# A change to a kernel

A Trainium2 kernel in raw Bass. Each change is traced through the code before it is run; then its result is given, and at the end why.

## The inputs

From the reference program:

~~~python
D_MODEL = 1024
BATCH = 1
SEQ = 256
DEPTH = 2
CHUNK = 64
Q_BLOCK = 128
EPS = 1e-6
NEG_INF = -1e30
GM_WIDTH = 512
GM_GROUPS = 4
GM_CH = GM_WIDTH // GM_GROUPS
GM_SPAN = 128
MLA_HEADS = 4
MLA_Q_RANK = 256
MLA_KV_RANK = 128
MLA_NOPE = 128
MLA_ROPE = 64
MLA_V = 128
ROPE_THETA = 10000.0
DIFF_HEADS = 4
DIFF_HEAD = 64
DIFF_V = 2 * DIFF_HEAD
REL_BUCKETS = 32
REL_MAX_DIST = 128
N_BRANCH = 3
BRANCH_WIDTH = 512
FFN_DENSE = 2816
N_EXPERTS = 8
TOP_K = 2
FFN_EXPERT = 3584
N_DENSE = (DEPTH + 1) // 2
N_MOE = DEPTH // 2
A_COLS = 2 * GM_WIDTH
C_Q_COLS = DIFF_HEADS * 2 * DIFF_HEAD
C_K_COLS = DIFF_HEADS * 2 * DIFF_HEAD
C_V_COLS = DIFF_HEADS * DIFF_V
IN_SIZES = (A_COLS, MLA_Q_RANK, MLA_KV_RANK, MLA_ROPE, C_Q_COLS, C_K_COLS, C_V_COLS)
IN_SPLITS = tuple(int(v) for v in np.cumsum(IN_SIZES)[:-1])
IN_WIDTH = int(sum(IN_SIZES))
kernel_name = 'hybrid_gmlp_mla_diffattn_moe_encoder'
~~~

The reference program's inputs, by name, type and shape:

~~~text
x: float32 [1, 256, 1024]
g_mix: float32 [2, 1024]
w_in: float32 [2, 1024, 3008]
gm_ln_g: float32 [2, 512]
gm_ln_b: float32 [2, 512]
gm_w_s: float32 [2, 4, 128, 128]
gm_b_s: float32 [2, 4, 128]
mla_g_cq: float32 [2, 256]
mla_g_ckv: float32 [2, 128]
mla_w_uq: float32 [2, 256, 768]
mla_w_ukv: float32 [2, 128, 1024]
diff_lq1: float32 [2, 64]
diff_lk1: float32 [2, 64]
diff_lq2: float32 [2, 64]
diff_lk2: float32 [2, 64]
diff_g_sub: float32 [2, 128]
rel_bias: float32 [32, 4]
w_gate: float32 [2, 3, 1024, 1024]
b_gate: float32 [2, 3, 1024]
w_branch: float32 [2, 3, 512, 1024]
w_o: float32 [2, 1024, 1024]
g_ffn: float32 [2, 1024]
ffn_w1: float32 [1, 1024, 2816]
ffn_w3: float32 [1, 1024, 2816]
ffn_w2: float32 [1, 2816, 1024]
moe_router: float32 [1, 1024, 8]
moe_w1: float32 [1, 8, 1024, 3584]
moe_w3: float32 [1, 8, 1024, 3584]
moe_w2: float32 [1, 8, 3584, 1024]
g_final: float32 [1024]
~~~

## The kernel

This version passes the check below. Parts that the changes do not touch are left out, as marked.

~~~python
import math
from contextlib import ExitStack
import concourse.bass as bass
from concourse import mybir
F32 = mybir.dt.float32
F32R = mybir.dt.float32r
I32 = mybir.dt.int32
ALU = mybir.AluOpType
ACT = mybir.ActivationFunctionType
AX = mybir.AxisListType
P = 128
TOKENS, D, DEPTH = 256, 1024, 2
NB = TOKENS // P
KD = D // P
EPS = 1e-6
MASKED = -1e30
CHUNK = 64
HEADS = 4
GM = 512
QR, KVR, NOPE, ROPE, VD = 256, 128, 128, 64, 128
HD = 64
QC = NOPE + ROPE
CW = QR + KVR + ROPE
FD, FE, NE = 2816, 3584, 8
MLA_SCALE = float(NOPE + ROPE) ** -0.5
DIFF_SCALE = float(HD) ** -0.5
BUCKETS, MAX_DIST = 32, 128
SCORE = P + TOKENS
SLOT = P
EXTRA = 2 * TOKENS // (SLOT + 1)
SLOTS = NE + EXTRA
MORE = -(-TOKENS // SLOT) - 1
NM = NE * MORE
FC = 512
STEPS = FE // FC
UNITS = 6 * STEPS
RING, EHI = 14, 3
# ... lines 38 to 42 left out
R_MIX = 0
R_FFN = R_MIX + DEPTH * KD
R_BG = R_FFN + DEPTH * KD
R_CQ = R_BG + DEPTH * 3 * KD
R_CKV = R_CQ + DEPTH * 2
R_SUB = R_CKV + DEPTH
R_BS = R_SUB + DEPTH
ROWS = R_BS + DEPTH * 4
T_ID = 0
T_TRI = T_ID + P
T_IOTA = T_TRI + P
T_LOW = T_IOTA + SLOT
T_THR = T_LOW + NE * NE
T_EID = T_THR + NM
T_TRIM = T_EID + NM
T_IDX = T_TRIM + NM * NM
T_COS = T_IDX + EXTRA
T_SIN = T_COS + NB * ROPE // 2
T_W = T_SIN + NB * ROPE // 2
MIX_UNITS = 34
G_DQ, G_DK, G_C, G_DV, G_V, G_U = range(6)
G_GATES = [6, 7, 8, 9, 10, 13]
G_BRS = [11, 12, 14, 15, 16, 17]
G_O = 18
MIX_GROUPS = 20
BR_READS = [(1, 1), (0, 1), (0, 2), (1, 2), (0, 3), (1, 3)]
RAW, HI = 4, 3
FSTEPS = -(-FD // 512)
FFN_UNITS = 6 * FSTEPS
LAYER0_UNITS = MIX_UNITS + FFN_UNITS
def group_units(g):
    if g >= G_O:
        return [MIX_UNITS - 4 + g - G_O, MIX_UNITS - 2 + g - G_O]
    first = sum(1 if i in G_BRS else 2 for i in range(g))
    return [first] if g in G_BRS else [first, first + 1]
def last_unit(g):
    return group_units(g)[-1]
MIX_USES = (
# ... lines 81 to 88 left out
USES = (
# ... lines 90 to 93 left out
def nth_use(key):
    at = [k for k, _ in USES].index(key)
    bank = USES[at][1]
    return bank, sum(b == bank for _, b in USES[:at + 1])
def lambda_init(layer):
    return 0.8 - 0.6 * math.exp(-0.3 * layer)
def encoder(nc, ins, out):
    ctx = ExitStack()
    with ctx:
        arena_bytes = 212480
        base = -(-nc.sbuf_base // 32) * 32
        ctx.enter_context(nc.sbuf_tensor("arena", [P, arena_bytes // 4], F32))
        def at(name, offset, shape, dtype=F32):
            size = 4
            for n in shape[1:]:
                size *= n
            assert offset + size <= arena_bytes, name
            return nc.alloc_sbuf_tensor_at(name, shape, dtype, offset=base + offset)
        place = [0]
        def keep(name, shape, dtype=F32):
            size = 4
            for n in shape[1:]:
                size *= n
            t = at(name, place[0], shape, dtype)
            place[0] += -(-size // 32) * 32
            return t
        X = keep("X", [P, NB, D])
# ... lines 121 to 124 left out
        tab = keep("tab", [P, T_W])
# ... lines 126 to 143 left out
        def w(name, offset, shape, dtype=F32):
            return at(name, work + offset, shape, dtype)
# ... lines 146 to 208 left out
        E_GATES, E_MERGED = 7, 3
# ... lines 210 to 220 left out
        GT = w("GT", o + 10240, [SLOT, NB, P])
# ... lines 222 to 252 left out
        big = [ctx.enter_context(nc.psum_tensor(f"big{i}", [P, 2, 512], F32)) for i in range(2)]
        small = ctx.enter_context(nc.psum_tensor("small", [P, 4, 512], F32))
        def sem(name):
            return ctx.enter_context(nc.semaphore(name))
# ... lines 257 to 275 left out
        x_ready = sem("x_ready")
# ... lines 277 to 316 left out
        fh_ready = sem("fh_ready")
# ... lines 318 to 353 left out
        skew = nc.dram_tensor("skew", [P, HEADS * (2 * TOKENS - 1)], F32, kind="Internal")
# ... lines 355 to 373 left out
        def ffn_width(f):
            return min(512, FD - 512 * f)
        def ffn_unit(f, m):
            wd = ffn_width(f)
            if m < 4:
                src = ins["ffn_w1" if m < 2 else "ffn_w3"]
                src = src[0, 512 * (m % 2):512 * (m % 2) + 512, 512 * f:512 * f + wd]
            else:
                src = ins["ffn_w2"][0, 512 * f:512 * f + wd, 512 * (m - 4):512 * (m - 4) + 512]
            return src.rearrange("(k p) n -> p k n", p=P)
# ... lines 384 to 391 left out
        NU = len(units)
        def expert_step(n):
            if n < 4:
                return 0, n // 2, n % 2
            if n >= UNITS - 2:
                return STEPS - 1, 2, n % 2
            f, m = (n - 4) // 6 + 1, (n - 4) % 6
            return (f, m // 2, m % 2) if m < 4 else (f - 1, 2, m % 2)
        HIDDEN = [6 * f + 3 if f else 5 for f in range(STEPS)]
        TURNED = [min(6 * f + 5, UNITS - 2) if f else 7 for f in range(STEPS)]
        W1_END = [6 * f - 1 if f else 1 for f in range(STEPS)]
        W3_END = [6 * f + 1 if f else 3 for f in range(STEPS)]
        def ffn_base(f):
            return MIX_UNITS + (6 * f - 2 if f else 0)
        def group_end(l, g):
            return l * LAYER0_UNITS + last_unit(g) + 1
        def bc(ap, axis, shape):
            return ap.unsqueeze(axis).to_broadcast(shape)
        ROW_LOADS = (
# ... lines 411 to 420 left out
        def _(sp):
            for b in range(NB):
                sp.dma_start(X[:, b, :], ins["x"][0, b * P:(b + 1) * P, :]).then_inc(x_in, 16)
            sp.dma_start(tab[:, :], ins["table"]).then_inc(rows_in, 16)
            for r0, src in ROW_LOADS:
                sp.dma_start(prow[r0:r0 + src.shape[0], :], src).then_inc(rows_in, 16)
# ... lines 427 to 431 left out
            def expert_unit(e, n):
                f, m, j = expert_step(n)
                if m < 2:
                    src = ins[("moe_w1", "moe_w3")[m]][0, bass.ds(e, 1), 512 * j:512 * j + 512, FC * f:FC * f + FC]
                else:
                    src = ins["moe_w2"][0, bass.ds(e, 1), FC * f:FC * f + FC, 512 * j:512 * j + 512]
                return src.rearrange("e (k p) n -> p (e k) n", p=P)
            def load_expert(s, e, first=False):
                for n in range(UNITS):
                    if not first or n >= RING:
                        sp.wait_ge(eunit_done, UNITS * s + (n - RING + 1))
                    elif n == 0:
                        sp.wait_ge(merged_ready, 4 * DEPTH)
                    elif n == E_GATES:
                        sp.wait_ge(mlo_ready, 2 * DEPTH)
                    elif n == E_GATES + E_MERGED:
                        sp.wait_ge(unit_done, NU)
                    sp.dma_start(eraw[n % RING][:, :, :], expert_unit(e, n)).then_inc(eraw_in[n % RING], 16)
# ... lines 450 to 465 left out
            def middle_weights(l):
                row = ins["gm_ln_g"][l:l + 1, :].to_broadcast([P, GM])
                pool.dma_start(lng[:, :], row).then_inc(mix_in, 16)
                row = ins["gm_ln_b"][l:l + 1, :].to_broadcast([P, GM])
                pool.dma_start(lnb[:, :], row).then_inc(mix_in, 16)
                pool.dma_start(wuq[:, :, :], ins["mla_w_uq"][l].rearrange("(k p) n -> p k n", p=P)).then_inc(mix_in, 16)
                pool.dma_start(wukv[:, :], ins["mla_w_ukv"][l]).then_inc(mix_in, 16)
                pool.dma_start(wsr[:, :, :], ins["gm_w_s"][l].rearrange("g p q -> p g q")).then_inc(mix_in, 16)
# ... lines 474 to 495 left out
        FIRST_LOADS = 2 + 4
        MIX_LOADS = 5
        BLOCK_COLS = ((0, P), (P, TOKENS))
        EARLY = EHI
        def gather_bank(s, i):
            return 2 if isinstance(s, int) and s == 0 and i == 1 else 3
        def flat2(ap):
            return ap.rearrange("p a n -> p (a n)")
        @block.scalar
        def _(act):
            split = [0]
            def split_to(n):
                while split[0] <= min(n, NU - 1):
                    u = split[0]
                    _, kt, cols = units[u]
                    act.wait_ge(raw_in[u % RAW], 16 * (u // RAW + 1))
                    if u >= HI:
                        act.wait_ge(unit_done, u - HI + 1)
                    act.activation(whi[u % HI][:, 0:kt, 0:cols], raw[u % RAW][:, 0:kt, 0:cols],
                                   ACT.Copy).then_inc(hi_ready, 1)
                    split[0] += 1
            def norm_stats(n, ready=None, count=0):
                act.activation(warm[:, n:n + 1], eps[:, :], ACT.Sqrt)
                for half in range(2):
                    for b in range(NB):
                        if n == 0 and half == 0:
                            act.wait_ge(x_in, 16 * NB)
                        elif n:
                            act.wait_ge(ready, count + 2 * half + b + 1)
                        part = slice(512 * half, 512 * half + 512)
                        i = act.activation(xn[:, b, part], X[:, b, part], ACT.Square,
# ... lines 527 to 529 left out
                act.activation(nsd[:, n, :], nvar[:, n, :], ACT.Sqrt, scale=1.0 / D, bias=eps[:, :]).then_inc(sd_ready, 1)
            def norm(n, gain, ready=None, count=0):
                norm_stats(n, ready, count)
                act.wait_ge(rs_ready, n + 1)
                act.activation(xn[:, 1, :], X[:, 1, :], ACT.Copy, scale=nrs[:, n, 1:2]).then_inc(xn_ready[1], 1)
                if n == 0:
                    split_to(0)
                    act.wait_ge(pcol_ready, 1)
                for k in range(KD):
                    q, j = k // 2, k % 2
                    act.wait_ge(norm_turned, 4 * n + q + 1)
                    act.activation(hhi[:, k, :], big[q // 2][:, q % 2, 256 * j:256 * j + 256], ACT.Copy,
                                   scale=pcol[:, gain + k:gain + k + 1]).then_inc(norm_hi, 1)
            def copy_small(l, use, dst, cols=512):
                bank, n = nth_use((l, use))
                act.wait_ge(filled[bank], n)
                act.activation(dst, small[:, bank, 0:cols], ACT.Copy).then_inc(freed[bank], 1)
            def round_small(l, use, dst, ready, scale=1.0):
                bank, n = nth_use((l, use))
                act.wait_ge(filled[bank], n)
                act.activation(dst, small[:, bank, :], ACT.Copy, scale=scale).then_inc(ready, 1)
            def gate(l, i):
                n, half = divmod(i, 2)
                g = G_GATES[i]
                act.wait_ge(unit_done, group_end(l, g))
                for t in range(4):
                    k = 4 * half + t
                    c = (l * 3 + n) * KD + k
                    a = act.activation(gates[n][:, k, :], big[g % 2][:, t // 2, 256 * (t % 2):256 * (t % 2) + 256],
                                       ACT.Tanh, bias=bgh[:, c:c + 1], scale=0.5)
                a.then_inc(gate_done[g % 2], 1)
            def mixer(l):
# ... lines 562 to 567 left out
                act.wait_ge(unit_done, group_end(l, G_DQ))
                act.activation(flat2(qdT[:, :, :]), flat2(big[0][:, :, :]), ACT.Copy).then_inc(qd_ready, 1)
                split_to(u0 + 8)
                act.wait_ge(unit_done, group_end(l, G_C))
                act.activation(csb[:, :, :], big[0][:, :, 0:CW], ACT.Copy).then_inc(c_ready, 1)
                if l == 0:
                    act.wait_ge(dots_ready, 1)
# ... lines 575 to 580 left out
                for b in range(NB):
                    i = act.activation(vsb[:, b, :], big[0][:, b, :], ACT.Gelu_apprx_tanh,
                                       accum_out=st[:, 0, b:b + 1])
                i.then_inc(gelu_v, 1)
                split_to(u0 + 14)
                act.wait_ge(unit_done, group_end(l, G_U))
                act.activation(usb[:, :, :], big[1][:, :, :], ACT.Gelu_apprx_tanh).then_inc(gelu_u, 1)
                copy_small(l, "QN0", flat2(qnT[:, 0:2, :]))
                copy_small(l, "QN1", flat2(qnT[:, 2:4, :]))
# ... lines 590 to 651 left out
                split_to(u0 + 27)
                round_small(l, "DT0", flat2(bhi[2][:, 0:2, :]), bh_ready[2], gsub[:, l:l + 1])
                round_small(l, "DT1", flat2(bhi[2][:, 2:4, :]), bh_ready[2], gsub[:, l:l + 1])
                gate(l, 5)
                for half in range(2):
# ... lines 657 to 661 left out
            def dense():
                norm(1, R_FFN, x_ready, 0)
                for f in range(FSTEPS):
                    b = ffn_base(f)
                    nt = ffn_width(f) // P
                    n = nt * TOKENS
                    split_to(b + 4)
                    act.wait_ge(unit_done, b + 2)
                    act.activation(flat2(fsil[:, 0:nt, :]), flat2(big[0][:, :, :])[:, 0:n], ACT.Silu).then_inc(fsil_ready, 1)
                    split_to(b + 6)
                    act.wait_ge(fh_ready, f + 1)
                    act.activation(fhi[f % 2][:, 0:nt, :], fh[:, 0:nt, :], ACT.Copy).then_inc(fhi_ready, 1)
                split_to(LAYER0_UNITS)
# ... lines 675 to 681 left out
            def unit_hi(s, n):
                act.wait_ge(eraw_in[n % RING], 16 * (UNITS // RING * s + n // RING + 1))
                if not (isinstance(s, int) and s == 0 and n < EHI):
                    act.wait_ge(eunit_done, UNITS * s + (n - EHI + 1))
                act.activation(ehi[n % EHI][:, :, :], eraw[n % RING][:, :, :], ACT.Copy).then_inc(ehi_ready, 1)
            def gathered(s, i):
                act.wait_ge(gather_done, 2 * s + i + 1)
                act.activation(flat2(hehi[:, 4 * i:4 * i + 4, :]), small[:, gather_bank(s, i), :],
                               ACT.Copy).then_inc(hehi_ready, 1)
            def outputs(s):
                act.wait_ge(eunit_done, UNITS * s + UNITS)
                act.activation(ysb[:, :], flat2(small[0:SLOT, 0:2, :]), ACT.Copy).then_inc(y_ready, 1)
            def slot(s, first=False):
                for n in range(UNITS):
# ... lines 696 to 699 left out
                    if n % 6 == 3:
                        f = n // 6
                        act.wait_ge(eunit_done, UNITS * s + W1_END[f] + 1)
                        act.activation(hid[f % 2][:, :], big[0][0:SLOT, f % 2, :], ACT.Silu).then_inc(sil_done, 1)
                    if n == UNITS - 2:
                        gathered(s + 1, 0)
# ... lines 706 to 717 left out
            for i in range(2):
                gathered(0, i)
            slot(0, first=True)
            act.wait_ge(routed, 1)
            last = act.value_load(metai[0:1, EXTRA:EXTRA + 1], min_val=NE - 1, max_val=SLOTS - 1)
# ... lines 723 to 731 left out
        def _(dve):
            steps = [0]
            def own(ins):
                steps[0] += 1
                ins.then_inc(dve_step, 1)
                dve.wait_ge(dve_step, steps[0])
            split = [0]
            def split_to(n):
                while split[0] <= min(n, NU - 1):
                    u = split[0]
                    _, kt, cols = units[u]
                    dve.wait_ge(hi_ready, u + 1)
                    dve.tensor_tensor(wlo[u % RAW][:, 0:kt, 0:cols], raw[u % RAW][:, 0:kt, 0:cols],
                                      whi[u % HI][:, 0:kt, 0:cols].bitcast(F32), ALU.subtract).then_inc(lo_ready, 1)
                    split[0] += 1
            def norm(n, gain=None):
                dve.wait_ge(ss_ready, n + 1)
                dve.tensor_tensor(nvar[:, n, :], nss[:, n, 0, :], nss[:, n, 1, :], ALU.add).then_inc(var_ready, 1)
                dve.wait_ge(sd_ready, n + 1)
                dve.reciprocal(nrs[:, n, :], nsd[:, n, :]).then_inc(rs_ready, 1)
                dve.wait_ge(rs_ready, n + 1)
                if gain is None:
                    return
                dve.tensor_scalar(xn[:, 0, :], X[:, 0, :], nrs[:, n, 0:1], None, ALU.mult).then_inc(xn_ready[0], 1)
                if n == 0:
                    split_to(0)
                for k in range(KD):
                    q, j = k // 2, k % 2
                    if not j:
                        dve.wait_ge(norm_hi, KD * n + k + 2)
                    i = dve.scalar_tensor_tensor(
                        hlo[:, k, :], big[q // 2][:, q % 2, 256 * j:256 * j + 256], pcol[:, gain + k:gain + k + 1],
                        hhi[:, k, :].bitcast(F32), ALU.mult, ALU.subtract)
                    if k % 4 == 3:
                        i.then_inc(pair_free[q // 2], 1)
            def wait_filled(l, use):
                bank, n = nth_use((l, use))
                dve.wait_ge(filled[bank], n)
                return bank
            def rest_small(l, use, dst, hi, hi_sem, hi_count, scale=1.0):
                bank = wait_filled(l, use)
                dve.wait_ge(hi_sem, hi_count)
                dve.scalar_tensor_tensor(dst, small[:, bank, :], scale, hi.bitcast(F32), ALU.mult,
                                         ALU.subtract).then_inc(freed[bank], 1)
            def negated_max(scores, dst, c, keys):
                return dve.tensor_reduce(dst, scores[:, :, c:c + keys], AX.X, ALU.max, negate=True)
            def rope(x1, x2, cos, sin, t1, t2, out1, out2):
                dve.tensor_tensor(t1, x1, cos, ALU.mult)
                own(dve.tensor_tensor(t2, x2, sin, ALU.mult))
                own(dve.tensor_tensor(out1, t1, t2, ALU.subtract))
                dve.tensor_tensor(t1, x2, cos, ALU.mult)
                own(dve.tensor_tensor(t2, x1, sin, ALU.mult))
                return dve.tensor_tensor(out2, t1, t2, ALU.add)
            HR = ROPE // 2
            cos = tab[:, T_COS:T_COS + NB * HR].rearrange("p (b r) -> p b r", b=NB)
            sin = tab[:, T_SIN:T_SIN + NB * HR].rearrange("p (b r) -> p b r", b=NB)
            def diff_scores(l, j):
                for i in range(4 * j, 4 * j + 4):
                    bank = wait_filled(l, f"D{i}")
                    dve.scalar_tensor_tensor(sd[:, i, :], small[:, bank, 0:SCORE], DIFF_SCALE, bmask[:, i // 2, :],
                                             ALU.mult, ALU.add).then_inc(freed[bank], 1)
                dve.wait_ge(freed[3], nth_use((l, f"D{4 * j + 3}"))[1])
                m = st[:, 10 + j, :].rearrange("p (i b) -> p i b", b=2)
                negated_max(sd[:, 4 * j:4 * j + 4, :], m[:, :, 0], 0, P)
                negated_max(sd[:, 4 * j:4 * j + 4, :], m[:, :, 1], P, TOKENS).then_inc(dmax_ready, 1)
            def mixer(l):
# ... lines 798 to 814 left out
                dve.wait_ge(unit_done, group_end(l, G_DK))
                dve.tensor_copy(flat2(kdT[:, :, :]), flat2(big[1][:, :, :])).then_inc(kd_ready, 1)
                split_to(u0 + 8)
                if l == 0:
# ... lines 819 to 834 left out
                dve.wait_ge(unit_done, group_end(l, G_DV))
                dve.tensor_copy(dv[:, :, :], big[1][:, :, :]).then_inc(dv_ready, 1)
                dve.wait_ge(csd_ready, l + 1)
                own(dve.reciprocal(st[:, 3, 0:4], st[:, 2, 0:4]))
# ... lines 839 to 926 left out
                def values(j):
                    bank = wait_filled(l, f"AV{j}")
                    dve.tensor_copy(od[:, 2 * j:2 * j + 2, :, :].rearrange("p h b n -> p (h b n)"),
                                    small[:, bank, :]).then_inc(freed[bank], 1)
                def branch(i):
# ... lines 932 to 941 left out
                    if i > 2:
                        dve.wait_ge(merged_ready, 4 * l + i - 2)
                    dve.scalar_tensor_tensor(flat2(dst), flat2(gates[n][:, part, :]), 1.0, flat2(big[pr][:, :, :]),
                                             ALU.add, ALU.mult).then_inc(br_read[pr], 1)
                    if n:
# ... lines 947 to 965 left out
                for j in range(2):
                    rest_small(l, f"DT{j}", flat2(blo[2][:, 2 * j:2 * j + 2, :]), flat2(bhi[2][:, 2 * j:2 * j + 2, :]),
                               bh_ready[2], 2 * l + j + 1, gsub[:, l:l + 1])
                for i in range(2, 6):
# ... lines 970 to 985 left out
                for g in (G_O, G_O + 1):
                    dve.wait_ge(unit_done, group_end(l, g))
                    for b in range(NB):
                        part = X[:, b, 512 * (g - G_O):512 * (g - G_O) + 512]
                        dve.tensor_tensor(part, part, big[g % 2][:, b, :], ALU.add).then_inc(x_ready, 1)
            def dense():
                norm(1, R_FFN)
                for f in range(FSTEPS):
                    b = ffn_base(f)
                    nt = ffn_width(f) // P
                    n = nt * TOKENS
                    split_to(b + 4)
                    split_to(b + 5)
                    dve.wait_ge(unit_done, b + 4)
                    dve.wait_ge(fsil_ready, f + 1)
                    dve.tensor_tensor(flat2(fh[:, 0:nt, :]), flat2(fsil[:, 0:nt, :]), flat2(big[1][:, :, :])[:, 0:n],
                                      ALU.mult).then_inc(fh_ready, 1)
                    split_to(b + 6)
                    dve.wait_ge(fhi_ready, f + 1)
                    dve.tensor_tensor(flo[f % 2][:, 0:nt, :], fh[:, 0:nt, :], fhi[f % 2][:, 0:nt, :].bitcast(F32),
                                      ALU.subtract).then_inc(flo_ready, 1)
                split_to(LAYER0_UNITS)
                for half in range(2):
                    dve.wait_ge(unit_done, LAYER0_UNITS - 1 + half)
                    for b in range(NB):
                        part = X[:, b, 512 * half:512 * half + 512]
                        dve.tensor_tensor(part, part, small[:, 2 * b + half, :], ALU.add).then_inc(x_ready, 1)
# ... lines 1013 to 1017 left out
            dve.wait_ge(pcol_turned, 1)
            own(dve.tensor_copy(pcol[:, :], big[0][:, 0, 0:ROWS]))
            for i in range(DEPTH):
                dve.tensor_scalar(gsub[:, i:i + 1], pcol[:, R_SUB + i:R_SUB + i + 1], 1.0 - lambda_init(i), None, ALU.mult)
# ... lines 1022 to 1026 left out
            def unit_lo(s, n):
                dve.wait_ge(ehi_ready, UNITS * s + n + 1)
                dve.tensor_tensor(elo[n % RING][:, :, :], eraw[n % RING][:, :, :],
                                  ehi[n % EHI][:, :, :].bitcast(F32), ALU.subtract).then_inc(elo_ready, 1)
# ... lines 1031 to 1034 left out
            own(dve.tensor_copy(lg[:, :, :], small[:, 1, 0:NB * NE].rearrange("p (b e) -> p b e", b=NB)))
            low = bc(tab[:, T_LOW:T_LOW + NE * NE].rearrange("p (e f) -> p e f", e=NE), 1, [P, NB, NE, NE])
            mine = bc(lg[:, :, :], 3, [P, NB, NE, NE])
            other = bc(lg[:, :, :], 2, [P, NB, NE, NE])
# ... lines 1039 to 1044 left out
            dve.tensor_scalar(sel[:, :, :], rank[:, :, :], 2.0, None, ALU.is_lt).then_inc(sel_ready, 1)
            dve.tensor_reduce(lmax[:, :], lg[:, :, :], AX.X, ALU.max, negate=True).then_inc(lmax_ready, 1)
            dve.wait_ge(pos_done, 1)
            places = small[:, 1, 0:NB * NE].rearrange("p (b e) -> p b e", b=NB)
            own(dve.scalar_tensor_tensor(pos[:, :, :], places, 1.0, sel[:, :, :], ALU.add, ALU.mult))
            own(dve.tensor_scalar(qS[:, :, 0:NE], pos[:, :, :], -1.0, None, ALU.add))
            iota = tab[:, T_IOTA:T_IOTA + SLOT]
            def picked(s):
                for b in range(NB):
                    i = dve.tensor_scalar(Gm[:, b, :], iota, qS[:, b, bass.ds(s, 1)], None, ALU.is_equal)
                i.then_inc(g_ready, 1)
            def gated(s):
                for b in range(NB):
                    i = dve.tensor_scalar(Gg[:, b, :], iota, qS[:, b, bass.ds(s, 1)], gS[:, b, bass.ds(s, 1)],
                                          ALU.is_equal, ALU.mult)
                i.then_inc(gg_ready, 1)
            def gathered(s, i):
                dve.wait_ge(hehi_ready, 2 * s + i + 1)
                dve.tensor_tensor(flat2(helo[:, 4 * i:4 * i + 4, :]), small[:, gather_bank(s, i), :],
                                  flat2(hehi[:, 4 * i:4 * i + 4, :]).bitcast(F32), ALU.subtract).then_inc(he_ready, 1)
            def gate_values():
                dve.wait_ge(lexp_ready, 1)
                dve.wait_ge(sel_ready, 1)
                own(dve.tensor_tensor(ex[:, :, :], ex[:, :, :], sel[:, :, :], ALU.mult))
                own(dve.tensor_reduce(lsum[:, :], ex[:, :, :], AX.X, ALU.add))
                own(dve.reciprocal(lrec[:, :], lsum[:, :]))
                for b in range(NB):
                    i = dve.tensor_scalar(gS[:, b, 0:NE], ex[:, b, :], lrec[:, b:b + 1], None, ALU.mult)
                own(i)
                gated(0)
            thr = tab[:, T_THR:T_THR + NM].rearrange("p (e r) -> p e r", r=MORE)
            def extra_slots():
                dve.wait_ge(counts_read, 1)
                own(dve.tensor_tensor(need[:, :].rearrange("p (e r) -> p e r", r=MORE), bc(rank[:, 0, :], 2, [P, NE, MORE]),
                                      thr, ALU.is_gt))
                own(dve.tensor_tensor(mm[:, :, :], tab[:, T_TRIM:T_TRIM + NM * NM].rearrange("p (m n) -> p m n", n=NM),
                                      bc(need[:, :], 1, [P, NM, NM]), ALU.mult))
                own(dve.tensor_reduce(idx[:, :], mm[:, :, :], AX.X, ALU.add))
                for i in range(EXTRA):
                    d = dve.scalar_tensor_tensor(pick[:, i, :], idx[:, :], float(i), need[:, :], ALU.is_equal, ALU.mult)
                own(d)
                own(dve.tensor_tensor(tmp[:, :, :], pick[:, :, :], bc(tab[:, T_EID:T_EID + NM], 1, [P, EXTRA, NM]), ALU.mult))
                own(dve.tensor_reduce(meta[:, 0:EXTRA], tmp[:, :, :], AX.X, ALU.add))
                own(dve.tensor_reduce(meta[:, EXTRA:EXTRA + 1], need[:, :], AX.X, ALU.add))
                own(dve.tensor_scalar(meta[:, EXTRA:EXTRA + 1], meta[:, EXTRA:EXTRA + 1], float(NE - 1), None, ALU.add))
            def extra_places():
                for b in range(NB):
                    qm1 = bc(flat2(qm[:, :, :]), 1, [P, EXTRA, NM])
                    own(dve.tensor_tensor(qm[:, :, :], bc(qS[:, b, 0:NE], 2, [P, NE, MORE]), thr, ALU.subtract))
                    own(dve.tensor_tensor(tmp[:, :, :], pick[:, :, :], qm1, ALU.mult))
                    own(dve.tensor_reduce(qS[:, b, NE:SLOTS], tmp[:, :, :], AX.X, ALU.add))
                    own(dve.tensor_copy(qm[:, :, :], bc(gS[:, b, 0:NE], 2, [P, NE, MORE])))
                    own(dve.tensor_tensor(tmp[:, :, :], pick[:, :, :], qm1, ALU.mult))
                    own(dve.tensor_reduce(gS[:, b, NE:SLOTS], tmp[:, :, :], AX.X, ALU.add))
                dve.tensor_copy(metai[:, 0:EXTRA + 1], meta[:, 0:EXTRA + 1]).then_inc(routed, 1)
# ... lines 1100 to 1106 left out
            def spread_add(s, i):
                dve.wait_ge(spread_done, 4 * s + i + 1)
                part = X[:, i // 2, 512 * (i % 2):512 * (i % 2) + 512]
                dve.tensor_tensor(part, part, small[:, 3, :], ALU.add).then_inc(spread_added, 1)
            def slot(s, first=False):
                for n in range(UNITS):
# ... lines 1113 to 1122 left out
                    if n in HIDDEN:
                        f = HIDDEN.index(n)
                        dve.wait_ge(eunit_done, UNITS * s + W3_END[f] + 1)
                        dve.wait_ge(sil_done, STEPS * s + f + 1)
                        dve.tensor_tensor(hid[f % 2][:, :], hid[f % 2][:, :], big[1][0:SLOT, f % 2, :],
                                          ALU.mult).then_inc(act_done, 1)
                    if n == 20:
# ... lines 1130 to 1141 left out
                gathered(s + 1, 1)
            slot(0, first=True)
            dve.wait_ge(routed, 1)
            last = dve.value_load(metai[0:1, EXTRA:EXTRA + 1], min_val=NE - 1, max_val=SLOTS - 1)
            with dve.Fori(1, last + 1) as s:
                slot(s)
            for i in range(4):
                half, b = divmod(i, 2)
                dve.wait_ge(spread_done, 4 * last + i + 1)
                part = X[:, b, 512 * half:512 * half + 512]
                dve.tensor_tensor(part, part, big[half][:, b, :], ALU.add).then_inc(spread_added, 1)
            norm(4)
            dve.wait_ge(fin_in, 16)
# ... lines 1155 to 1158 left out
        def _(pe):
            ident = tab[:, T_ID:T_ID + P]
            def mm3(o, sh, sl, mh, ml, start, stop, **kw):
                pe.matmul(o, sh, mh, start=start, stop=False, **kw)
                pe.matmul(o, sh, ml, start=False, stop=False, **kw)
                return pe.matmul(o, sl, mh, start=False, stop=stop, **kw)
            def token_unit(u, outs, ahi, alo, k0, first, last):
                _, kt, cols = units[u]
                pe.wait_ge(lo_ready, u + 1)
                for b in range(NB):
                    for k in range(kt):
                        i = mm3(outs[b][:, 0:cols], ahi[:, k0 + k, b * P:b * P + P], alo[:, k0 + k, b * P:b * P + P],
                                whi[u % HI][:, k, 0:cols], wlo[u % RAW][:, k, 0:cols],
                                first and k == 0, last and k == kt - 1)
                i.then_inc(unit_done, 1)
            def feature_unit(u, pr, ahi, alo, k0, first, last):
                _, kt, cols = units[u]
                pe.wait_ge(lo_ready, u + 1)
                for n in range(cols // P):
                    for k in range(kt):
                        i = mm3(big[pr][:, n // 2, 256 * (n % 2):256 * (n % 2) + 256],
                                whi[u % HI][:, k, n * P:n * P + P], wlo[u % RAW][:, k, n * P:n * P + P],
                                ahi[:, k0 + k, :], alo[:, k0 + k, :],
                                first and k == 0 and n % 2 == 0, last and k == kt - 1, skip_group_check=True)
                i.then_inc(unit_done, 1)
            def features(l, g, ready=None, count=0, after=None):
                for j in range(2):
                    if j and after is not None:
                        after()
                    if ready is not None:
                        pe.wait_ge(ready[j], count)
                    feature_unit(l * LAYER0_UNITS + last_unit(g) - 1 + j, g % 2, hhi, hlo, 4 * j, j == 0, j == 1)
            def tokens(l, g):
                for j in range(2):
                    token_unit(l * LAYER0_UNITS + last_unit(g) - 1 + j, [big[g % 2][:, b, :] for b in range(NB)],
                               hhi, hlo, 4 * j, j == 0, j == 1)
            def branch(l, i):
                feature_unit(l * LAYER0_UNITS + last_unit(G_BRS[i]), G_BRS[i] % 2, bhi[i // 2], blo[i // 2], 0, True, True)
            def turn(o, src, n=P):
                return pe.transpose(o, src, ident[0:n, 0:n])
            def take(l, use):
                bank, n = nth_use((l, use))
                if n > 1:
                    pe.wait_ge(freed[bank], n - 1)
                return bank
            def wait_out(l, *uses):
                for use in uses:
                    bank, n = nth_use((l, use))
                    pe.wait_ge(freed[bank], n)
            def norm(n):
                for k in range(KD):
                    q, j = k // 2, k % 2
                    for b in range(NB):
                        if k == 0:
                            pe.wait_ge(xn_ready[b], n + 1)
                        i = turn(big[q // 2][:, q % 2, 256 * j + P * b:256 * j + P * b + P], xn[:, b, k * P:k * P + P])
                    if j:
                        i.then_inc(norm_turned, 1)
            def probs_turn(l, use, src):
                bank = take(l, use)
                for c in range(3):
                    i = turn(small[:, bank, c * P:c * P + P], src[:, c * P:c * P + P])
                i.then_inc(filled[bank], 1)
            PIECES = ((0, 0, 0), (1, 0, 1), (1, 1, 2))
            def turn_six(l, use, srcs):
                bank = take(l, use)
                for c, src in enumerate(srcs):
                    i = turn(small[:, bank, c * P:c * P + P], src)
                i.then_inc(filled[bank], 1)
            def diff_products(l, j):
                for i in range(4 * j, 4 * j + 4):
                    bank, h, r = take(l, f"D{i}"), i // 2, HD * (i % 2)
                    for b, (c, keys) in enumerate(BLOCK_COLS):
                        m = pe.matmul(small[:, bank, c:c + keys], qdT[r:r + HD, h, b * P:b * P + P],
                                      kdT[r:r + HD, h, 0:keys], start=True, stop=True)
                    m.then_inc(filled[bank], 1)
            def diff_values(l, j):
                bank = take(l, f"AV{j}")
                for hh in range(2):
                    h = 2 * j + hh
                    wait_out(l, f"AT{h}")
                    for b, kb, c in PIECES:
                        col = (2 * hh + b) * P
                        m = pe.matmul(small[:, bank, col:col + P], pt[h][:, c * P:c * P + P],
                                      dv[:, kb, h * P:h * P + P], start=kb == 0, stop=kb == b)
                m.then_inc(filled[bank], 1)
            def mla_values(l, j):
                bank = take(l, f"PV{j}")
                for hh in range(2):
                    h = 2 * j + hh
                    wait_out(l, f"PT{h}")
                    for b, kb, c in PIECES:
                        col = (2 * hh + b) * P
                        m = pe.matmul(small[:, bank, col:col + P], vM[:, kb, h * P:h * P + P],
                                      pt[h][:, c * P:c * P + P], start=kb == 0, stop=kb == b)
                m.then_inc(filled[bank], 1)
            def mixer(l):
                norm(2 * l)
                features(l, G_DQ, pair_free, 2 * l + 1)
                if l == 0:
                    pe.wait_ge(rb4_ready, 1)
                    for h in range(HEADS):
                        bank = take("init", f"TV{h}")
                        pe.matmul(small[:, bank, 0:2 * TOKENS - 1], rb4[:, h, :], onehot[:, :], start=True,
                                  stop=True).then_inc(filled[bank], 1)
                features(l, G_DK)
                pe.wait_ge(qd_ready, l + 1)
# ... lines 1266 to 1297 left out
                for j in range(2):
                    bank = take(l, f"KT{j}")
                    for hh in range(2):
                        c = (2 * j + hh) * (NOPE + VD)
                        m = pe.matmul(small[:, bank, 256 * hh:256 * hh + 256], wukv[:, c:c + NOPE], ckvnT[:, :],
                                      start=True, stop=True)
                    m.then_inc(filled[bank], 1)
                wv = wukv[:, :].rearrange("p (h c) -> p h c", h=HEADS)[:, :, NOPE:NOPE + VD]
                for b in range(NB):
                    bank = take(l, f"V{b}")
                    pe.matmul(small[:, bank, :], ckvnT[:, b * P:b * P + P], wv, start=True, stop=True).then_inc(filled[bank], 1)
                pe.wait_ge(gelu_u, l + 1)
                features(l, G_GATES[1])
# ... lines 1311 to 1314 left out
                for b in range(NB):
                    bank = take(l, f"SP{b}")
                    for g in range(4):
                        m = pe.matmul(small[:, bank, g * P:g * P + P], wsT[:, g, :], vsb[:, b, g * P:g * P + P],
                                      start=True, stop=True)
                    m.then_inc(filled[bank], 1)
                pe.wait_ge(gate_done[0], 3 * l + 1)
                features(l, G_GATES[2])
                wait_out(l, "QN0", "QN1", "KT0", "KT1", "QT")
                for h in range(HEADS):
                    bank, r = take(l, f"M{h}"), ROPE * (h % 2)
                    for b, (c, keys) in enumerate(BLOCK_COLS):
                        pe.matmul(small[:, bank, c:c + keys], qnT[:, h, b * P:b * P + P], kT[:, h, 0:keys],
                                  start=True, stop=False)
                        m = pe.matmul(small[:, bank, c:c + keys], qrT[r:r + ROPE, h // 2, b * P:b * P + P],
                                      krT[r:r + ROPE, 0:keys], start=False, stop=True)
                    m.then_inc(filled[bank], 1)
                pe.wait_ge(gate_done[1], 3 * l + 1)
# ... lines 1333 to 1360 left out
                for j in range(2):
                    turn_six(l, f"DT{j}", [od[:, h, b, :] for h in (2 * j, 2 * j + 1) for b in range(NB)])
                wait_out(l, "PV0", "PV1")
                pe.wait_ge(br_read[0], 3 * l + 1)
                branch(l, 2)
                pe.wait_ge(gate_done[1], 3 * l + 3)
                branch(l, 3)
                wait_out(l, "DT0", "DT1")
                pe.wait_ge(br_read[0], 3 * l + 2)
                branch(l, 4)
                pe.wait_ge(br_read[1], 3 * l + 2)
                branch(l, 5)
                for j in range(2):
                    for g in (G_O, G_O + 1):
                        if not j:
                            pe.wait_ge(br_read[g % 2], 3 * l + 3)
                        pe.wait_ge(mlo_ready, 2 * l + j + 1)
                        token_unit(l * LAYER0_UNITS + group_units(g)[j], [big[g % 2][:, b, :] for b in range(NB)],
                                   hhi, hlo, 4 * j, j == 0, j == 1)
            def dense():
                norm(1)
                for f in range(FSTEPS + 1):
                    if f < FSTEPS:
                        b = ffn_base(f)
                        for m in range(2):
                            if f:
                                pe.wait_ge((fsil_ready, fh_ready)[m], f)
                            for j in range(2):
                                if f == 0 and m == 0:
                                    pe.wait_ge(pair_free[j], 2)
                                feature_unit(b + 2 * m + j, m, hhi, hlo, 4 * j, j == 0, j == 1)
                    if f:
                        pe.wait_ge(flo_ready, f)
                        for half in range(2):
                            u = (ffn_base(f) + 4 if f < FSTEPS else LAYER0_UNITS - 2) + half
                            token_unit(u, [small[:, 2 * b2 + half, :] for b2 in range(NB)],
                                       fhi[(f - 1) % 2], flo[(f - 1) % 2], 0, f == 1, f == FSTEPS)
            pe.wait_ge(rows_in, 16 * (1 + len(ROW_LOADS)))
            turn(big[0][:, 0, 0:ROWS], prow[:, :], ROWS).then_inc(pcol_turned, 1)
            pe.wait_ge(pcol_ready, 1)
            mixer(0)
            dense()
            mixer(1)
            norm(3)
            for p in range(2):
                pe.wait_ge(pair_free[p], 4)
            pe.wait_ge(rlo_ready, 1)
            wait_out(1, *(f"{n}{j}" for n in ("PV", "DT") for j in range(2)))
            for k in range(KD):
                i = mm3(small[0:NE, 0, 0:TOKENS], rhi[:, k, :], rlo[:, k, :], hhi[:, k, :], hlo[:, k, :],
                        k == 0, k == KD - 1)
            i.then_inc(logits_done, 1)
            pe.wait_ge(lgt_ready, 1)
            for b in range(NB):
                i = turn(small[:, 1, NE * b:NE * b + NE], lgT[:, b * P:b * P + P], NE)
            i.then_inc(logits_turned, 1)
            pe.wait_ge(sel_ready, 1)
            tri = tab[:, T_TRI:T_TRI + P]
            pe.matmul(small[:, 1, 0:NE], tri, sel[:, 0, :], start=True, stop=True)
            pe.matmul(small[:, 1, NE:2 * NE], ones[:, :], sel[:, 0, :], start=True, stop=False)
            pe.matmul(small[:, 1, NE:2 * NE], tri, sel[:, 1, :], start=False, stop=True)
            pe.matmul(small[:, 1, 2 * NE:3 * NE], ones[:, :], sel[:, 0, :], start=True, stop=False)
            pe.matmul(small[:, 1, 2 * NE:3 * NE], ones[:, :], sel[:, 1, :], start=False, stop=True).then_inc(pos_done, 1)
            def gather(s, i):
                for k in range(4):
                    for b in range(NB):
                        m = pe.matmul(small[:, gather_bank(s, i), SLOT * k:SLOT * k + SLOT], xn[:, b, (4 * i + k) * P:(4 * i + k + 1) * P],
                                      Gm[:, b, :], start=b == 0, stop=b == NB - 1)
                m.then_inc(gather_done, 1)
            def spread(s, i):
                if i:
                    pe.wait_ge(spread_added, 4 * s + i)
                half = 512 * (i % 2)
                pe.matmul(small[:, 3, :], GT[:, i // 2, :], ysb[:, half:half + 512],
                          start=True, stop=True).then_inc(spread_done, 1)
            def slot(s, first=False):
                for n in range(UNITS):
                    f, m, j = expert_step(n)
                    if n == 0:
                        pe.wait_ge(he_ready, 2 * s + 2)
                    if m < 2 and j == 0 and f >= 2:
                        pe.wait_ge((sil_done, act_done)[m], STEPS * s + f - 1)
                    if m == 2 and j == 0:
                        pe.wait_ge(alo_ready, STEPS * s + f + 1)
                        if f == 0 and not first:
                            pe.wait_ge(y_ready, s)
                        elif f == 0:
                            pe.wait_ge(counts_read, 1)
                    pe.wait_ge(elo_ready, UNITS * s + n + 1)
                    hi, lo = ehi[n % EHI], elo[n % RING]
                    if m < 2:
                        for k in range(4):
                            t = 4 * j + k
                            i = mm3(big[m][0:SLOT, f % 2, :], hehi[:, t, :], helo[:, t, :], hi[:, k, :], lo[:, k, :],
                                    t == 0, t == KD - 1)
                    else:
                        for k in range(4):
                            i = mm3(small[0:SLOT, j, :], ahi[f % 2][:, k, :], alo[f % 2][:, k, :],
                                    hi[:, k, :], lo[:, k, :], f == 0 and k == 0, f == STEPS - 1 and k == 3)
                    i.then_inc(eunit_done, 1)
                    if n in (4, 6, 8, 10) and not first:
                        if n == 4:
                            pe.wait_ge(y_ready, s)
                        spread(s - 1, (n - 4) // 2)
                    if n == 17:
                        if not first:
                            pe.wait_ge(spread_added, 4 * s)
                        pe.wait_ge(gg_ready, s + 1)
                        for b in range(NB):
                            i = turn(small[0:SLOT, 3, b * P:b * P + P], Gg[:, b, :])
                        i.then_inc(gt_done, 1)
                    if n == UNITS - 4:
                        pe.wait_ge(g_ready, s + 2)
                        pe.wait_ge(gt_ready, s + 1)
                        gather(s + 1, 0)
                    if n in HIDDEN:
                        f = HIDDEN.index(n)
                        pe.wait_ge(act_done, STEPS * s + f + 1)
                        if f:
                            pe.wait_ge(alo_ready, STEPS * s + f)
                        elif not first:
                            pe.wait_ge(alo_ready, STEPS * s)
                        for k in range(4):
                            i = turn(small[:, 2, SLOT * k:SLOT * k + SLOT], hid[f % 2][:, k * P:k * P + P], SLOT)
                        i.then_inc(hid_turned, 1)
                    if n == UNITS - 3:
                        pe.wait_ge(he_ready, 2 * s + 3)
                        gather(s + 1, 1)
            pe.wait_ge(xg_ready, NB)
            pe.wait_ge(g_ready, 1)
            for i in range(2):
                gather(0, i)
            slot(0, first=True)
            pe.wait_ge(routed, 1)
            last = pe.value_load(metai[0:1, EXTRA:EXTRA + 1], min_val=NE - 1, max_val=SLOTS - 1)
            with pe.Fori(1, last + 1) as s:
                slot(s)
            pe.wait_ge(he_ready, 2 * last + 4)
            pe.wait_ge(y_ready, last + 1)
            for half in range(2):
                for b in range(NB):
                    pe.matmul(big[half][:, b, :], GT[:, b, :], ysb[:, 512 * half:512 * half + 512],
                              start=True, stop=True).then_inc(spread_done, 1)
def constants():
    import numpy as np
    t = np.zeros((P, T_W), np.float32)
    i = np.arange(P)
    t[:, T_ID:T_ID + P] = np.eye(P)
    t[:, T_TRI:T_TRI + P] = i[:, None] < i[None, :]
    t[:, T_IOTA:T_IOTA + SLOT] = np.arange(SLOT)
    e = np.arange(NE)
    t[:, T_LOW:T_LOW + NE * NE] = (e[None, :] < e[:, None]).reshape(-1)
    m = np.arange(NM)
    t[:, T_THR:T_THR + NM] = (m % MORE + 1) * SLOT
    t[:, T_EID:T_EID + NM] = m // MORE
    t[:, T_TRIM:T_TRIM + NM * NM] = (m[None, :] < m[:, None]).reshape(-1)
    inv = np.float32(10000.0) ** (-np.arange(0, ROPE, 2, dtype=np.float32) / np.float32(ROPE))
    ang = np.arange(TOKENS, dtype=np.float32)[:, None] * inv.astype(np.float32)[None, :]
    for b in range(NB):
        c = b * ROPE // 2
        t[:, T_COS + c:T_COS + c + ROPE // 2] = np.cos(ang[b * P:b * P + P])
        t[:, T_SIN + c:T_SIN + c + ROPE // 2] = np.sin(ang[b * P:b * P + P])
    rel = np.arange(2 * TOKENS - 1) - (TOKENS - 1)
    nb = BUCKETS // 2
    exact = nb // 2
# ... lines 1526 to 1532 left out
NAMES = ("x", "g_mix", "w_in", "gm_ln_g", "gm_ln_b", "gm_w_s", "gm_b_s", "mla_g_cq", "mla_g_ckv", "mla_w_uq",
# ... lines 1534 to 1536 left out
def kernel(**inputs):
    import numpy as np
    import concourse.bacc as bacc
    from concourse.bass_utils import run_bass_kernel_spmd
    nc = bacc.Bacc("TRN2", target_bir_lowering=False, num_devices=1)
    arrays = {name: np.ascontiguousarray(inputs[name]) for name in NAMES}
    arrays["table"], arrays["onehot"] = constants()
    aps = {name: nc.dram_tensor(name, a.shape, F32, kind="ExternalInput").ap() for name, a in arrays.items()}
    out = nc.dram_tensor("out", (1, TOKENS, D), F32, kind="ExternalOutput").ap()
    encoder(nc, aps, out)
    result = run_bass_kernel_spmd(nc, [arrays], core_ids=[0])
    return result.results[0]["out"]
~~~

## The check

Each version is built for the chip and then run in the instruction-level simulator with its race detector on. The run must end, and the outputs must be finite and agree with the reference within bounds. A version can fail by a data race, a semaphore race, a deadlock, NaN or inf, wrong values, a read of memory that it has not written, or a refusal by the build. The simulator fills memory that was never written with NaN and refuses most reads of bytes that still belong to an earlier tile.

## Change 1, to the kernel above

~~~diff
--- before.py
+++ after.py
@@ -1205,7 +1205,13 @@
                 for use in uses:
                     bank, n = nth_use((l, use))
                     pe.wait_ge(freed[bank], n)
+            def busy(count):
+                for _ in range(count):
+                    pe.matmul(small[:, 3, :], ident, tab[:, 0:512], start=True, stop=True)
             def norm(n):
+                if n:
+                    wait_out((n - 1) // 2, "DT0", "DT1")
+                    busy(4)
                 for k in range(KD):
                     q, j = k // 2, k % 2
                     for b in range(NB):
@@ -1402,10 +1408,11 @@
             dense()
             mixer(1)
             norm(3)
+            wait_out(1, *(f"{n}{j}" for n in ("PV", "DT") for j in range(2)))
+            busy(2)
             for p in range(2):
                 pe.wait_ge(pair_free[p], 4)
             pe.wait_ge(rlo_ready, 1)
-            wait_out(1, *(f"{n}{j}" for n in ("PV", "DT") for j in range(2)))
             for k in range(KD):
                 i = mm3(small[0:NE, 0, 0:TOKENS], rhi[:, k, :], rlo[:, k, :], hhi[:, k, :], hlo[:, k, :],
                         k == 0, k == KD - 1)
@@ -1414,6 +1421,7 @@
             for b in range(NB):
                 i = turn(small[:, 1, NE * b:NE * b + NE], lgT[:, b * P:b * P + P], NE)
             i.then_inc(logits_turned, 1)
+            busy(2)
             pe.wait_ge(sel_ready, 1)
             tri = tab[:, T_TRI:T_TRI + P]
             pe.matmul(small[:, 1, 0:NE], tri, sel[:, 0, :], start=True, stop=True)
@@ -1486,6 +1494,7 @@
                     if n == UNITS - 3:
                         pe.wait_ge(he_ready, 2 * s + 3)
                         gather(s + 1, 1)
+            busy(1)
             pe.wait_ge(xg_ready, NB)
             pe.wait_ge(g_ready, 1)
             for i in range(2):
~~~

### Trace

1. The diff, in order.
- Hunk 1 adds `busy(count)`: plain fp32 matmuls from `ident` and `tab[:, 0:512]` into `small[:, 3, :]` (PSUM bank 3 of `small`), with no increment. In `norm(n)` for n > 0 it adds `wait_out((n - 1) // 2, "DT0", "DT1")` and `busy(4)`.
- Hunk 2 moves the PV/DT `wait_out(1, ...)` above the `pair_free` and `rlo_ready` waits, and adds `busy(2)`.
- Hunk 3 adds `busy(2)` after `logits_turned`, before `sel_ready`.
- Hunk 4 adds `busy(1)` before the `xg_ready` wait and the first `gather`.

2. Are the operands legal? MORE = 2 - 1 = 1, so NM = 8; EXTRA = 512 // 129 = 3. T_IOTA = 256, T_LOW = 384, T_THR = 448, T_EID = 456, T_TRIM = 464, T_IDX = 528, T_COS = 531, T_SIN = 595, T_W = 659. Columns 0:512 lie inside `tab`. The output is 512 fp32, exactly one 2 KiB bank, and the stationary operand is 128x128. The table is loaded before use: `pe.wait_ge(rows_in, 16 * (1 + len(ROW_LOADS)))` stands before every call. The operands are legal and written.

3. `norm(1)`, called by `dense()` after `mixer(0)`. The index is (1 - 1) // 2 = 0, so the DT uses of layer 0 are waited on. Could another reader of bank 3 be open? The mixer tail has already passed `wait_out(l, "PV0", "PV1")` and `wait_out(l, "DT0", "DT1")`. `rest_small` waits for ACT's count before its `freed` increment, so both readers of a DT bank are covered. The bank list in `USES` is left out, but each reuse goes through `take`, and the printed tail waits for the last four uses. Nothing visible is open in bank 3 here.

4. Does `busy(4)` in `norm(1)` disturb the dense accumulation that follows? `token_unit(..., f == 1, ...)` starts its groups with `start=True`, after `busy` on the same queue. PE matmuls complete in program order, so the junk is overwritten rather than added to.

5. `norm(2)`, called as the first line of `mixer(1)`. Its index is (2 - 1) // 2 = 0, again the layer 0 DT uses. Those counts were reached before `dense()` began, so this wait passes at once. What was written in bank 3 since? In `dense()`, `[small[:, 2 * b2 + half, :] for b2 in range(NB)]` gives banks 0 and 2 for half 0, banks 1 and 3 for half 1. Bank 3 therefore holds the FFN output for block 1, columns 512:1024.

6. Who reads it? DVE's `dense()` ends with `dve.wait_ge(unit_done, LAYER0_UNITS - 1 + half)`, then `dve.tensor_tensor(part, part, small[:, 2 * b + half, :], ALU.add).then_inc(x_ready, 1)`. At half = 1 it waits for `unit_done` = LAYER0_UNITS, the very last dense unit, then reads bank 1 and, at b = 1, bank 3.

7. Does PE wait for that read? After the unit that raises `unit_done` to LAYER0_UNITS, PE's next items are the stale `freed` waits and four `busy` matmuls into bank 3. The wait that would follow DVE's additions is `pe.wait_ge(xn_ready[b], n + 1)`, and it stands after `busy(4)`. No `x_ready` wait is in PE's printed path, and the dense adds do not increment `freed`. The write is thus unordered with the DVE read. It starts directly behind the last matmul, while DVE must still add bank 1 before bank 3. The Trainium skill's PSUM page says that a TensorE write and a VectorE read of one bank and quadrant together are a collision; a write finishing earlier would replace the FFN sum by table values.

8. `norm(3)` has index 1: layer 1's DT uses, already drained, as in step 3. Layer 1's projection adds read `big`, not `small`.

9. Hunk 2: the moved wait is earlier on the same queue, so it still precedes the logits writes. Its increments do not depend on anything PE issues afterwards, hence no cycle. Hunk 3: the logits and their transposes use banks 0 and 1; `busy` is in bank 3.

10. Hunk 4: no printed reader of bank 3 is pending before `gather(0, 0)`, which uses `gather_bank(0, 0)` = 3 and starts afresh with `start=b == 0`. In-order PE writes close this one.

11. Weighing. No deadlock arises, since every new wait names a count already met. The places in steps 3, 8, 9 and 10 look closed; the one at `norm(2)` does not. The unordered pair, `busy(4)` writing `small[:, 3, :]` against DVE's final dense add reading it, is present on every schedule. Wrong values in X would be its result, but the race detector should report the access first. The forecast is a data race at the start of `mixer(1)`.

Verdict before the run: it fails with a data race (chance of passing: 3 in 100).

### Result

The version failed with a data race.

~~~text
PsumBankConflict: PSUM bank conflict (core 0): DVE READ(small) and the earlier PE WRITE(small) both use PSUM bank 7, partitions 0-31, and nothing orders them: the earlier instruction is PE instruction #2847 and engine DVE is only synchronized with PE instructions through #2843.
Prior Instruction I-6661 :  PE Matmult out=[dt.float32@small_set+1536:[[2048, 128], [1, 512]]] in=[dt.float32@tab_53_set:[[659, 128], [1, 512]], dt.float32@tab_53_set:[[659, 128], [1, 128]]] start_tensor_calc=True stop_tensor_calc=True tile_size=(128, 128) tile_position=(0, 0) 
Current Instruction I-2783 : DVE TensorTensor out=[dt.float32@X_49_set+1536:[[2048, 128], [1, 512]]] in=[dt.float32@X_49_set+1536:[[2048, 128], [1, 512]], dt.float32@small_set+1536:[[2048, 128], [1, 512]]] op=AluOpType.add  update:S[x_ready]++1
~~~

## Trying a fix

Step 7 found it: #2847 is the last of `norm(2)`'s four `busy` matmuls, and DVE, synchronized through #2843, reads `small_set+1536`, bank 7. PE must first wait for that add: `x_ready` at 8, four from `mixer(0)`, four from `dense()`. No other printed `busy` place has it.

~~~diff
--- before.py
+++ after.py
@@ -1212,4 +1212,6 @@
                 if n:
                     wait_out((n - 1) // 2, "DT0", "DT1")
+                    if n == 2:
+                        pe.wait_ge(x_ready, 8)
                     busy(4)
                 for k in range(KD):
~~~

The eighth `x_ready` increment sits on the very add that reads bank 3, so `busy(4)` now follows it. DVE reaches that add from matmuls PE has already issued, so no cycle forms; increments 9 to 12 need `mixer(1)` matmuls that follow the wait. The risk is an `x_ready` increment or a bank 3 reader in left-out lines, at `norm(1)`, `norm(3)` or the router. The printed waits make both unlikely. Chance of passing: 90 in 100.

The patched version passed the check.

The run confirms that `norm(2)` was the one place the check objected to; the patched version was not run on a chip. The patch cures the fault: the eighth `x_ready` increment belongs to the last dense add, so PE waits for that read and nothing later. It gives up the overlap of `busy(4)` with DVE's final dense adds. All hunks stay, though none was tested alone, and no other printed place needs mending.

## Why change 1 failed

The rule, from the message and the Trainium skill's PSUM page, is that PE and DVE accesses to one bank and quadrant need an order. Before the change PE wrote nothing after the dense units until `xn_ready`, which follows the adds through ACT's `x_ready` waits. A chip would be harmed: the `start=True` matmuls overwrite the FFN sum before or while DVE reads it, giving wrong values or `PSUM_COLLISION` (not run).

The trace in hindsight. Steps 5 to 7 decided it, and they hold: the wait in `norm(2)` is stale, and PE has no wait on DVE's adds before `busy(4)`. Step 3 leaned on the left-out `USES` list and a partly left-out mixer. The patched version keeps `busy` in bank 3 at every call, so its pass in the simulator supports steps 3, 8, 9 and 10. The trace named no second fault, and the patched run showed none.

To carry over. When filler matmuls are put into a PSUM bank, find the last reads of that bank before each call, by every engine, and check that PE has already waited for something that follows those reads, directly or through another engine. A count that belongs to an older use of the bank does not order them.
